# A change to a kernel

A Trainium2 kernel in Tile for eight cores. Each change is traced through the code before it is run; then its result is given, and at the end why.

## The inputs

From the reference program:

~~~python
D_MODEL = 1024
BATCH = 1
SEQ = 2048
DEPTH = 1
CHUNK = 64
Q_BLOCK = 2 * CHUNK
N_META = 16
HEAD_DIM = 64
SB_HEADS = 8
SB_WIDTH = SB_HEADS * HEAD_DIM
LRU_WIDTH = D_MODEL - SB_WIDTH
LRU_BLOCKS = 8
LRU_BLOCK_DIM = LRU_WIDTH // LRU_BLOCKS
LRU_C = 8.0
LRU_CONV = 4
D_FF = 2816
FFN_CONV = 3
IN_COLS = 3 * SB_WIDTH + 2 * LRU_WIDTH
EPS = 1e-6
kernel_name = "hymba_stickbreak_rglru_convffn"
_drawn_inputs = setup_float32
def setup_float32(seed: int = 0) -> dict:
    key = jax.random.key(0)
    ks = jax.random.split(key, 24)
    f32 = jnp.float32
    def nrm(k, shape, scale):
        return jax.random.normal(k, shape, f32) * scale
    a8 = jax.random.uniform(ks[12], (DEPTH, LRU_WIDTH), f32, 0.9, 0.999)
    a_base = a8 ** (1.0 / LRU_C)
    lru_lambda = jnp.log(a_base) - jnp.log1p(-a_base)
    return {
        "x": nrm(ks[0], (BATCH, SEQ, D_MODEL), 1.0),
        "meta_tokens": nrm(ks[1], (N_META, D_MODEL), 1.0),
        "norm1_g": 1.0 + nrm(ks[2], (DEPTH, D_MODEL), 0.01),
        "w_in": nrm(ks[3], (DEPTH, D_MODEL, IN_COLS), D_MODEL ** -0.5),
        "q_norm_g": 1.0 + nrm(ks[4], (DEPTH, HEAD_DIM), 0.01),
        "k_norm_g": 1.0 + nrm(ks[5], (DEPTH, HEAD_DIM), 0.01),
        "conv_w": nrm(ks[6], (DEPTH, LRU_CONV, LRU_WIDTH), LRU_CONV ** -0.5),
        "conv_b": nrm(ks[7], (DEPTH, LRU_WIDTH), 0.01),
        "w_rg_a": nrm(ks[8], (DEPTH, LRU_BLOCKS, LRU_BLOCK_DIM, LRU_BLOCK_DIM), LRU_BLOCK_DIM ** -0.5),
        "b_rg_a": nrm(ks[9], (DEPTH, LRU_WIDTH), 0.01),
        "w_rg_i": nrm(ks[10], (DEPTH, LRU_BLOCKS, LRU_BLOCK_DIM, LRU_BLOCK_DIM), LRU_BLOCK_DIM ** -0.5),
        "b_rg_i": nrm(ks[11], (DEPTH, LRU_WIDTH), 0.01),
        "lru_lambda": lru_lambda,
        "w_out": nrm(ks[13], (DEPTH, D_MODEL, D_MODEL), D_MODEL ** -0.5),
        "norm2_g": 1.0 + nrm(ks[14], (DEPTH, D_MODEL), 0.01),
        "w_ffn_in": nrm(ks[15], (DEPTH, D_MODEL, 2 * D_FF), D_MODEL ** -0.5),
        "ffn_conv_w": nrm(ks[16], (DEPTH, FFN_CONV, 2 * D_FF), FFN_CONV ** -0.5),
        "ffn_conv_b": nrm(ks[17], (DEPTH, 2 * D_FF), 0.01),
        "w_ffn_out": nrm(ks[18], (DEPTH, D_FF, D_MODEL), D_FF ** -0.5),
    }
def setup_float32(seed=0):
    import zlib
    import numpy as np
    out = dict(_drawn_inputs(seed))
    spreads = {}
    factors = {'norm1_g': 8.0,
     'q_norm_g': 51.186,
     'k_norm_g': 45.778,
     'b_rg_a': 47.665,
     'b_rg_i': 37.288,
     'norm2_g': 41.292,
     'ffn_conv_b': 40.565,
     'conv_b': 7.113}
    for name, (base, spread) in spreads.items():
        noise = np.random.default_rng([zlib.crc32(name.encode()), seed]).standard_normal(out[name].shape)
        drawn = base * np.exp(spread * noise) if base else spread * noise
        out[name] = __import__('jax').numpy.asarray(drawn.astype(out[name].dtype))
    for name, factor in factors.items():
        out[name] = (out[name] * factor).astype(out[name].dtype)
    return out
def setup_inputs():
    return {k: jnp.asarray(v).astype(jnp.bfloat16) for k, v in setup_float32(0).items()}
~~~

## The kernel

This version passes the check below. Parts that the changes do not touch are left out, as marked.

~~~python
import heapq
import concourse.bass as bass
import concourse.tile as tile
from concourse import mybir
F32 = mybir.dt.float32
BF = mybir.dt.bfloat16
AF = mybir.ActivationFunctionType
OP = mybir.AluOpType
RG = [list(range(8))]
EPS = 1e-6
ALL = ("core_a", "core_b", "hbm")
NB = 17
FIRST = 1040
NFF = 22
def input_shard_spec():
    return {
        "conv_w": (None, None, ALL),
        "conv_b": (None, ALL),
        "w_rg_a": (None, ALL, None, None),
        "b_rg_a": (None, ALL),
        "w_rg_i": (None, ALL, None, None),
        "b_rg_i": (None, ALL),
        "lru_lambda": (None, ALL),
# ... lines 24 to 28 left out
class Op:
    def __init__(self, eng, dur, fn, deps, prio, lat, acq, n):
        self.eng, self.dur, self.fn, self.prio, self.lat, self.acq, self.n = eng, dur, fn, prio, lat, acq, n
        self.deps = [d for d in deps if d is not None]
        self.succ = []
        self.rel = []
        self.tile = self.slot = None
        self.nrel = 0
        self.t0 = self.t1 = None
class Sched:
    X = 0.11
    def __init__(self):
        self.ops = []
    def add(self, eng, dur, fn, deps=(), prio=0, lat=0.0, acq=None, rel=()):
        o = Op(eng, dur, fn, deps, prio, lat, acq, len(self.ops))
        self.ops.append(o)
        for a in rel:
            if a is not None:
# ... lines 47 to 52 stand in the diff
        for o in self.ops:
            o.left = len(o.deps)
            o.ready = 0.0
            for d in o.deps:
                d.succ.append(o)
        ev = []
        engs = {}
        cnt = [0]
        def push(t, kind, o):
            cnt[0] += 1
            heapq.heappush(ev, (t, cnt[0], kind, o))
        def avail(o, t):
# ... lines 65 to 72 stand in the diff
            for p in o.acq if isinstance(o.acq, (list, tuple)) else [o.acq]:
                if p.free:
                    o.slot = (p, p.free.pop(0))
                    o.tile = p.tiles[o.slot[1]]
                    return True
            return False
        for o in self.ops:
# ... lines 80 to 82 left out
        while ev:
            t = ev[0][0]
            while ev and ev[0][0] <= t + 1e-9:
                _, _, kind, o = heapq.heappop(ev)
                if kind == "avail":
                    avail(o, t)
                elif kind == "done":
                    for a in o.rel:
                        a.nrel -= 1
                        if a.nrel == 0:
                            a.slot[0].free.append(a.slot[1])
                    for s in o.succ:
                        s.left -= 1
                        s.ready = max(s.ready, t + (0.05 if s.eng == o.eng else self.X) + o.lat)
                        if s.left == 0:
                            push(max(t, s.ready), "avail", s)
            for e in engs.values():
                if e[0] > t + 1e-9 or not e[1]:
                    continue
# ... lines 102 to 109 stand in the diff
                        push(o.t1, "done", o)
                        push(o.t1, "wake", None)
                        break
                    skipped.append(x)
                for x in skipped:
                    heapq.heappush(e[1], x)
        stuck = [o for o in self.ops if o.eng is not None and o.t0 is None]
        assert not stuck, f"{len(stuck)} operations were never started"
        return order
def pe_t(cols):
    return cols / 1950.0 + 0.03
def act_t(n, psum=True, ptr=0):
    return n / 1200.0 + (0.051 if psum else 0.093) + 0.093 * ptr
# ... lines 123 to 129 stand in the diff
    V, S, G, PE, Q = nc.vector, nc.scalar, nc.gpsimd, nc.tensor, nc.sync
    x, meta, w_in = ins["x"], ins["meta_tokens"], ins["w_in"]
    pid = nc.partition_id()
    pools = []
    def pool(name, bufs=1, space=None):
        cm = tc.tile_pool(name=name, bufs=bufs, **({"space": space} if space else {}))
        p = cm.__enter__()
        pools.append(cm)
        return p
    cst = pool("cst")
    ar = pool("ar")
    off = [0]
    def arena(shape, dt, name, bufs=1):
        n = 1
        for v in shape[1:]:
            n *= v
        n = (n * (4 if dt == F32 else 2) + 31) // 32 * 32
        o = off[0]
        off[0] += n * bufs
        if bufs == 1:
            return lambda: ar.tile(shape, dt, name=name, tag=name, bufs=1, offset=o)
        return lambda: [ar.tile(shape, dt, name=f"{name}{i}", tag=f"{name}{i}", bufs=1, offset=o + i * n)
                        for i in range(bufs)]
    a_xT = arena([128, 8, NB * 128], BF, "xT")
    a_wg = arena([128, 8, 320], BF, "wg")
    a_par_r = arena([44, 5, 128], BF, "par_r")
    a_gq_b = arena([128, 2, 64], BF, "gq_b")
    a_g1r = arena([8, 128], BF, "g1r")
    a_st = arena([128, 8], F32, "st", 4)
    a_rr = arena([128, 3], F32, "rr", 4)
    a_jg = arena([128, 128], BF, "jg")
    a_jk = arena([128, 128], BF, "jk")
# ... lines 162 to 171 stand in the diff
    a_r2 = arena([128, 130], F32, "r2")
    a_A = arena([128, NFF, 128], BF, "A")
    a_t0, a_t1 = [arena([128, 128], F32, n, 4) for n in ("t0", "t1")]
    a_sg, a_ug = [arena([128, 128], F32, n, 3) for n in ("sg", "ug")]
    a_fo = arena([128, 1024], BF, "fo")
    a_w2 = arena([128, 1024], BF, "w2", 11)
    mmp = pool("mm", 1, bass.MemoryType.PSUM)
    mm = Slots([mmp.tile([128, 512], F32, name=f"mm{i}") for i in range(3)])
    zs = Slots([mmp.tile([128, 512], F32, name=f"z{i}") for i in range(2)])
    TPt = mmp.tile([128, 2, 512], BF, name="TPt")
    tps = Slots([TPt[:, i, 0:384] for i in range(2)])
    WTt = mmp.tile([128, 2, 4, 128], BF, name="WTt")
    wts = Slots([WTt[:, i] for i in range(2)])
    O4 = mmp.tile([128, 4, 64], F32, name="O4")
    os_ = Slots([O4[:, i, :] for i in range(4)])
# ... lines 187 to 192 stand in the diff
                    in_=w_in[0, :, bass.ds(pid * 64 + i * 512, 64)].rearrange("(k p) c -> p k c", p=128))
    V.memset(xT[:, :, 0:112], 0.0)
    Q.dma_start_transpose(out=xT[:, :, 112:128], in_=meta[:, :])
    for a, b in ((0, 256), (256, 512), (512, 1024), (1024, 1536), (1536, 2048)):
        Q.dma_start_transpose(out=xT[:, :, 128 + a:128 + b], in_=x[0, a:b, :])
    gq_b = a_gq_b()
    S.dma_start(out=gq_b[:, 0, :], in_=ins["q_norm_g"][0:1, :].to_broadcast([128, 64]))
    S.dma_start(out=gq_b[:, 1, :], in_=ins["k_norm_g"][0:1, :].to_broadcast([128, 64]))
    ident = cst.tile([128, 128], BF, name="ident")
    G.memset(ident[:], 1.0)
    G.affine_select(out=ident[:], in_=ident[:], compare_op=OP.is_equal, fill=0.0, base=0,
                    pattern=[[-1, 128]], channel_multiplier=1)
    maskneg = cst.tile([128, 128], BF, name="maskneg")
    G.memset(maskneg[:], 0.0)
    G.affine_select(out=maskneg[:], in_=maskneg[:], compare_op=OP.is_gt, fill=-1e30, base=0,
                    pattern=[[-1, 128]], channel_multiplier=1)
    onesb = cst.tile([128, 128], BF, name="onesb")
    V.memset(onesb[:], 1.0)
    mhalf = cst.tile([128, 3], F32, name="mhalf")
    V.memset(mhalf[:], -0.5)
    identm = cst.tile([128, 128], BF, name="identm")
    V.tensor_scalar(out=identm[:], in0=ident[:], scalar1=1.0 / 1024, scalar2=None, op0=OP.mult)
    epsb = cst.tile([128, 1], F32, name="epsb")
    V.memset(epsb[:], EPS)
    par_r = a_par_r()
    V.memset(par_r[:], 0.0)
    lp_b = cst.tile([128, 8], BF, name="lp_b")
    wa_b = cst.tile([128, 2, 128], BF, name="wa_b")
# ... lines 221 to 227 stand in the diff
    for t in range(3):
        Q.dma_start(out=par_r[:, t, :], in_=ins["ffn_conv_w"][0, t, :].rearrange("(k p) -> k p", p=128))
    Q.dma_start(out=par_r[:, 3, :], in_=ins["ffn_conv_b"][0, :].rearrange("(k p) -> k p", p=128))
    Q.dma_start(out=par_r[0:8, 4, :], in_=ins["norm2_g"][0, :].rearrange("(k p) -> k p", p=128))
    wo = cst.tile([128, 8, 1024], BF, name="wo")
    w1 = cst.tile([128, 8, 5632], BF, name="w1")
    pre = nc.dram_tensor("pre", [16, 2, 1024], BF)
    XH = cst.tile([128, 1024], BF, name="XH")
    XO = [cst.tile([128, 1024], BF, name=f"XO{h}") for h in range(2)]
    V.memset(XH[:], 0.0)
    Q.dma_start(out=pre[0, :, :], in_=meta[14:16, :])
    Q.dma_start(out=pre[1:16, :, :], in_=x[0].rearrange("(s p) d -> s p d", p=128)[0:15, 126:128, :])
    for hf in range(2):
        Q.dma_start(out=wo[hf * 64:hf * 64 + 64, :, :],
                    in_=ins["w_out"][0, hf * 512:hf * 512 + 512, :].rearrange("(r p) d -> p r d", p=64))
    for h in range(2):
        Q.dma_start(out=XH[2 * h:2 * h + 2, :], in_=pre[bass.ds(pid + 8 * h, 1), :, :].rearrange("o t d -> (o t) d"))
        Q.dma_start(out=XO[h][:], in_=x[0, bass.ds(pid * 128 + 1024 * h, 128), :])
    wf = ins["w_ffn_in"][0].rearrange("(k p) c -> p k c", p=128)
    for q in range(4):
# ... lines 248 to 253 stand in the diff
    V.tensor_copy(out=g1[:], in_=g1_ps)
    gqk = cst.tile([128, 64], F32, name="gqk")
    V.tensor_tensor(out=gqk[:], in0=gq_b[:, 0, :], in1=gq_b[:, 1, :], op=OP.mult)
    for k in range(8):
        V.tensor_scalar(out=wg[:, k, :], in0=wg[:, k, :], scalar1=g1[:, k:k + 1], scalar2=None, op0=OP.mult)
    T = cst.tile([128, 3, NB * 128], BF, name="T")
    VV = cst.tile([128, NB, 64], BF, name="VV")
    SB = [cst.tile([128, 8, 130], BF, name=f"SB{h}") for h in range(2)]
    RV = [cst.tile([128, 8, 130], BF, name=f"RV{h}") for h in range(2)]
    BBt = [cst.tile([128, 513], F32, name=f"BB{i}") for i in range(3)]
    for t in BBt:
        V.memset(t[:, 512:513], 1.0)
    BBs = Slots(BBt)
    Ps = Slots([cst.tile([128, 513], F32, name=f"P{i}") for i in range(4)])
    ws_ = Slots([cst.tile([128, 512], BF, name=f"wq{i}") for i in range(3)])
    wss = Slots([cst.tile([128, 4, 128], BF, name=f"wqs{i}") for i in range(3)])
    OBt = [cst.tile([128, 128], BF, name=f"OB{i}") for i in range(2)]
    for t in OBt:
        V.memset(t[:], 0.0)
# ... lines 273 to 282 stand in the diff
    for b in range(1, NB):
        T_x[b] = at((10, 10, 11, 11, 15, 15, 15, 15, 19, 19, 19, 19, 23, 23, 23, 23)[b - 1])
# ... lines 285 to 301 stand in the diff
                [o_pt], prio=180, rel=[o_pt])
    sts, rrs, pks, kns = [Slots(a()) for a in (a_st, a_rr, a_pk, a_kn)]
    jg, jk = a_jg(), a_jk()
    done_T, done_V = {}, {}
    def stage_a(b):
        p = 100 + b
        bs = slice(b * 128, b * 128 + 128)
        def f_mm():
            gr = mmo.tile
            for k in range(8):
                PE.matmul(gr[:, 0:128], lhsT=xT[:, k, bs], rhs=xT[:, k, bs], start=(k == 0), stop=(k == 7))
            for k in range(8):
                PE.matmul(gr[:, 128:448], lhsT=xT[:, k, bs], rhs=wg[:, k, :], start=(k == 0), stop=(k == 7))
        mmo = add("PE", pe_t(3584), f_mm, [T_W, T_x[b]], prio=p, acq=mm)
        def pp(a, e):
            return mmo.tile[:, 128 + a:128 + e]
        so = add("DVE", dve_t(128), lambda: V.scalar_tensor_tensor(
            out=jg[:], in0=mmo.tile[:, 0:128], scalar=1.0, in1=identm[:], op0=OP.mult, op1=OP.mult,
            accum_out=so.tile[:, 0:1]), [mmo], prio=p, acq=sts)
        so2 = add("DVE", 0.07, lambda: V.tensor_scalar(out=so.tile[:, 4:5], in0=so.tile[:, 0:1], scalar1=EPS,
                                                       scalar2=None, op0=OP.add), [so], prio=p)
        def f_sq():
            S.activation(out=jk[:, 0:64], in_=pp(0, 64), func=AF.Square, scale=0.125, accum_out=so.tile[:, 1:2])
            S.activation(out=jk[:, 64:128], in_=pp(64, 128), func=AF.Square, scale=0.125,
                         accum_out=so.tile[:, 2:3])
        sq = add("ACT", 0.4, f_sq, [so], prio=p)
        s3 = add("DVE", 0.07, lambda: V.scalar_tensor_tensor(
            out=so.tile[:, 5:7], in0=so.tile[:, 4:5].to_broadcast([128, 2]), scalar=EPS, in1=so.tile[:, 1:3],
            op0=OP.mult, op1=OP.add), [so2, sq], prio=p)
        rr = add("POOL", 0.85, lambda: G.tensor_tensor(out=rr.tile[:], in0=so.tile[:, 4:7], in1=mhalf[:], op=OP.pow),
                 [s3], prio=p, acq=rrs, rel=[so])
        kn = add("DVE", dve_t(64) + 0.06, lambda: V.scalar_tensor_tensor(
            out=kn.tile[:], in0=pp(64, 128), scalar=rr.tile[:, 2:3], in1=gqk[:], op0=OP.mult, op1=OP.mult),
            [rr], prio=p, acq=kns)
        kh = add("DVE", 0.1, lambda: V.tensor_copy(out=kh.tile[:, 0, :], in_=kn.tile[:]), [kn], prio=p, acq=pks)
        kl = add("POOL", 0.28, lambda: G.tensor_tensor(out=kh.tile[:, 1, :], in0=kn.tile[:], in1=kh.tile[:, 0, :],
                                                       op=OP.subtract), [kh], prio=p, rel=[kn])
        qo = add("ACT", 0.5, lambda: [
            S.activation(out=kh.tile[:, 2:4, :], in_=pp(0, 64).unsqueeze(1).to_broadcast([128, 2, 64]),
                         func=AF.Copy, scale=rr.tile[:, 1:2]),
            S.activation(out=kh.tile[:, 4:6, :], in_=pp(192, 320), func=AF.Copy, scale=rr.tile[:, 0:1])],
            [rr, kh], prio=p)
        vo = add("DVE", dve_t(64) + 0.06, lambda: V.tensor_scalar(
            out=VV[:, b, :], in0=pp(128, 192), scalar1=rr.tile[:, 0:1], scalar2=None, op0=OP.mult), [rr], prio=p)
        fin = add(None, 0.0, None, [qo, vo], rel=[mmo, rr])
# ... lines 347 to 355 stand in the diff
    def attention(j, p):
        chunks = []
        hi = j
        while hi >= 0:
            lo = max(0, hi - 3)
            chunks.append((lo, hi))
            hi = lo - 1
        prev = {"sc": None, "av": None, "o": None}
        for lo, hi in chunks:
            chunk(j, lo, hi, p, prev)
        o, av = prev["o"], prev["av"]
        ob = add("DVE", dve_t(64), lambda: V.tensor_copy(out=ob.tile[:, 0:64], in_=o.tile), [av], prio=p, acq=OBs,
                 rel=[o])
        ot = add("PE", pe_t(128), lambda: PE.transpose(ot.tile[:, 0:128], ob.tile[:], ident[:]), [ob], prio=p, acq=tps,
                 rel=[ob])
        def f_sb():
            if j > 0:
                V.tensor_copy(out=SB[(j - 1) // 8][0:64, (j - 1) % 8, 2:130], in_=ot.tile[0:64, 0:128])
            if j < 16:
                V.tensor_copy(out=SB[j // 8][0:64, j % 8, 0:2], in_=ot.tile[0:64, 126:128])
        sb = add("DVE", 0.3, f_sb, [ot], prio=p, rel=[ot])
        if j <= 8:
            sb_done[0].append(sb)
        sb_done[1].append(sb)
    def chunk(j, lo, hi, p, prev):
        nb = hi - lo + 1
        c0, c1 = lo * 128, (hi + 1) * 128
        s0 = 112 if (lo == 0 and j > 0) else c0
        n = c1 - s0
        f0 = 512 - n
        diag = hi == j
        def f_qk():
            z = qk.tile
            PE.matmul(z[:, 0:nb * 128], lhsT=T[:, 1, j * 128:j * 128 + 128], rhs=T[:, 0, c0:c1], start=True,
                      stop=not diag)
            if diag:
                PE.matmul(z[:, (nb - 1) * 128:nb * 128], lhsT=ident[:], rhs=maskneg[:], start=False, stop=True)
        qk = add("PE", pe_t(nb * 128 + (128 if diag else 0)), f_qk, [done_T[b] for b in range(lo, hi + 1)] + [done_T[j], last.get("qk")],
                 prio=p, acq=zs)
        sg = add("ACT", act_t(n), lambda: S.activation(out=sg.tile[:, f0:512], in_=qk.tile[:, s0 - c0:c1 - c0],
                                                       func=AF.Sigmoid, scale=-0.125), [qk, last.get("sg")], prio=p, acq=BBs, rel=[qk])
        psc = prev["sc"]
        def f_sc():
            B, P = sg.tile, so.tile
            V.tensor_tensor_scan(out=P[:, f0:513][:, ::-1], data0=B[:, f0:513][:, ::-1], data1=B[:, f0:513][:, ::-1],
                                 initial=(1.0 if psc is None else psc.tile[:, psc.f0:psc.f0 + 1]),
                                 op0=OP.mult, op1=OP.bypass)
# ... lines 403 to 418 stand in the diff
            o = prev["o"].tile
            for i in reversed(range(nb)):
                PE.matmul(o, lhsT=cp.tile[:, i, :], rhs=VV[:, lo + i, :], start=(lo + i == j), stop=(lo + i == 0))
        av = add("PE", pe_t(nb * 64), f_av, [cp, prev["av"]] + [done_V[b] for b in range(lo, hi + 1)], prio=p,
                 acq=os_ if first else None, rel=[cp])
        if first:
# ... lines 425 to 503 stand in the diff
        return add("ACT", act_t(n, True, 1), lambda: S.activation(out=dst[:, c0:c0 + n], in_=gp.tile[:, 0:n],
                                                                  func=AF.Sigmoid, bias=lp[:, 5 + i:6 + i]), [gp],
                   prio=p, rel=[gp])
    cms = {}
    def f_enter(key, so):
        cm = tc.collective(replica_groups=RG, shared_outs=[so], sems=1)
        cms[key] = (cm, cm.__enter__())
    def f_send(key, dst, src, **kw):
        cm, cc = cms[key]
        (recv,) = cc.sems
        inc = cc.remote_dma_broadcast_einops(dst, src, remote_sem=recv, **kw)
        cc.wait_inc(recv, inc, acquire=[dst])
        cm.__exit__(None, None, None)
    EV = [nc.dram_tensor(f"EV{h}", [8, 128, 1024], BF) for h in range(2)]
    def ffn_tiles():
        d = {}
        d["hT"], d["hb"], d["sq"], d["hn"], d["r2"], d["A"], d["fo"] = a_hT(), a_hb(), a_sq(), a_hn(), a_r2(), a_A(), a_fo()
        for k, f in (("t0", a_t0), ("t1", a_t1), ("sg", a_sg), ("ug", a_ug), ("w2", a_w2)):
            d[k] = Slots(f())
        return d
    def ffn(h, p, arr, banks, D, prev):
        hT, hb, sq, hn, r2, A, fo = [D[k] for k in ("hT", "hb", "sq", "hn", "r2", "A", "fo")]
        sqs, hns, hbs = [], [], []
        def m_op(m):
            ms = slice(m * 128, (m + 1) * 128)
            def f():
                ps = o.tile
                for r in range(8):
                    if r == 7:
                        PE.matmul(ps[:, 0:2], lhsT=XH[:, ms], rhs=ident[:, 2 * h:2 * h + 2], start=False, stop=False)
                        PE.matmul(ps[:, 2:130], lhsT=XO[h][:, ms], rhs=ident[:], start=False, stop=False)
                    PE.matmul(ps[:, 0:130], lhsT=wo[:, r, ms], rhs=RV[h][:, r, :], start=(r == 0), stop=(r == 7))
            o = add("PE", pe_t(1200), f, [arr, T_wo], prio=p, acq=banks)
            cp = add("DVE", dve_t(130), lambda: V.tensor_copy(out=hT[:, m, :], in_=o.tile[:, 0:130]), [o] + prev["in"],
# ... lines 538 to 540 left out
            b = add("POOL", 0.3, lambda: G.tensor_copy(out=hb[:, m, :], in_=hT[:, m, :]), [cp] + prev["out"], prio=p)
# ... lines 542 to 546 left out
        ss = add("PE", pe_t(1040), lambda: [PE.matmul(ss.tile[:, 0:130], lhsT=onesb[:], rhs=sq[:, m, :], start=(m == 0),
                                                      stop=(m == 7)) for m in range(8)], sqs, prio=p, acq=banks)
        q1 = add("ACT", act_t(130) + 2.6, lambda: S.activation(out=r2[:], in_=ss.tile[:, 0:130], func=AF.Sqrt,
                                                               scale=1.0 / 1024, bias=epsb[:]), [ss], prio=p - 500,
                 rel=[ss])
        q2 = add("DVE", 1.2, lambda: V.reciprocal(out=r2[:], in_=r2[:]), [q1], prio=p - 500)
        hn_o = [add("DVE", dve_t(130) + 0.06, lambda m=m: V.scalar_tensor_tensor(
            out=hn[:, m, :], in0=hT[:, m, :], scalar=par[:, 4, m:m + 1], in1=r2[:], op0=OP.mult, op1=OP.mult),
            [q2, o_par] + prev["in"], prio=p) for m in range(8)]
        w2o, A_o, in_ops = [], [], []
        def w2_op(i):
            o = add("SP", 0.75, lambda: Q.dma_start(out=o.tile[:], in_=ins["w_ffn_out"][0, i * 128:(i + 1) * 128, :]),
                    [arr if h == 0 else prev["w2go"]], prio=p + i, lat=2.3, acq=D["w2"])
            w2o.append(o)
        for i in range(NFF):
            w2_op(i)
        def cv_op(i, s):
            ch = s * NFF + i
            w1c = T_w1[0 if i < 6 else 1 if i < 11 else 2 if i < 16 else 3]
            o = add("PE", pe_t(1040), lambda: [PE.matmul(o.tile[:, 0:130], lhsT=w1[:, k, ch * 128:(ch + 1) * 128],
                                                         rhs=hn[:, k, :], start=(k == 0), stop=(k == 7))
                                               for k in range(8)], hn_o + [w1c], prio=p + 20 + i, acq=banks)
            in_ops.append(o)
            t0 = add("ACT", act_t(128, True, 2), lambda: S.activation(
                out=t0.tile[:], in_=o.tile[:, 2:130], func=AF.Identity, scale=par[:, 2, ch:ch + 1],
                bias=par[:, 3, ch:ch + 1]), [o], prio=p + 20 + i, acq=D["t0"])
            def f1():
                V.scalar_tensor_tensor(out=t0.tile[:], in0=o.tile[:, 1:129], scalar=par[:, 1, ch:ch + 1], in1=t0.tile[:],
                                       op0=OP.mult, op1=OP.add)
                V.scalar_tensor_tensor(out=t1.tile[:], in0=o.tile[:, 0:128], scalar=par[:, 0, ch:ch + 1], in1=t0.tile[:],
                                       op0=OP.mult, op1=OP.add)
            t1 = add("DVE", 0.44, f1, [t0], prio=p + 20 + i, acq=D["t1"], rel=[o, t0])
            return t1
        def pair(i):
            u, g = cv_op(i, 0), cv_op(i, 1)
            s = add("ACT", act_t(128, False), lambda: S.activation(out=s.tile[:], in_=g.tile[:], func=AF.Sigmoid), [g],
                    prio=p + 20 + i, acq=D["sg"])
# ... lines 584 to 591 stand in the diff
        res = []
        def out_i(i, d, po):
            ds_ = slice(d * 512, d * 512 + 512)
            def f():
                ps = po[0].tile
                PE.matmul(ps[:], lhsT=A[:, i, :], rhs=w2o[i].tile[:, ds_], start=(i == 0), stop=(i == NFF - 1))
                if i == 0:
                    for m in range(4):
                        PE.matmul(ps[:, m * 128:(m + 1) * 128], lhsT=hb[:, d * 4 + m, 2:130], rhs=ident[:],
                                  start=False, stop=False)
            o = add("PE", pe_t(512 + (512 if i == 0 else 0)), f, [A_o[i], w2o[i], po[-1] if po else None] + hbs
                    + (in_ops[-4:] if i == 0 else []),
                    prio=p + 60 + i, acq=banks if i == 0 else None, rel=[w2o[i]])
            po.append(o)
# ... lines 606 to 609 left out
        outs_ = [o for po in pos for o in po]
        for d in range(2):
            res.append(add("ACT", act_t(512), lambda d=d: S.copy(out=fo[:, d * 512:(d + 1) * 512], in_=pos[d][0].tile[:]),
                           [pos[d][-1]] + prev["sent"], prio=p + 90, rel=[pos[d][0]]))
        en = add("POOL", 0.3, lambda: f_enter(f"o{h}", EV[h][:, :, :]), [arr if h == 0 else prev["ev"], hn_o[-1]]
                 + prev["arr1"], prio=p - 600)
        sd = add("POOL", 0.5, lambda: f_send(f"o{h}", EV[h][:, :, :], fo[:], repeat="R p f -> S R p f"), res + [en],
                 prio=p - 600, lat=9.0)
# ... lines 618 to 624 stand in the diff
        attention(j, 200 + 10 * j)
    lru(150)
    en0 = add("POOL", 0.3, lambda: f_enter("x0", RV[0][:]), [done_T[12]], prio=0)
    sd0 = add("POOL", 0.5, lambda: f_send("x0", RV[0][:], SB[0][:], rearrange="R p S c -> S p R c"), sb_done[0] + [en0],
              prio=0, lat=3.5)
    arr0 = add(None, 0, None, [sd0])
    for j in range(9, NB):
        attention(j, 200 + 10 * j)
    en1 = add("POOL", 0.3, lambda: f_enter("x1", RV[1][:]), [arr0], prio=0, lat=3.0)
    sd1 = add("POOL", 0.5, lambda: f_send("x1", RV[1][:], SB[1][:], rearrange="R p S c -> S p R c"), sb_done[1] + [en1],
              prio=0, lat=3.5)
# ... lines 636 to 642 stand in the diff
            if o.fn is not None:
                o.fn()
    for cm in reversed(pools):
        cm.__exit__(None, None, None)
~~~

## The check

Each version is built for the chip and then run in the instruction-level simulator with its race detector on. The run must end, and the outputs must be finite and agree with the reference within bounds. A version can fail by a data race, a semaphore race, a deadlock, NaN or inf, wrong values, a read of memory that it has not written, or a refusal by the build. The simulator fills memory that was never written with NaN and refuses most reads of bytes that still belong to an earlier tile. Tile gives a tile its slot at its first write; tiles of one tag take their slots in the order in which the code first writes them, while other ready work may be reordered; a deadlock over slots is found when the kernel is built.

## Change 1, to the kernel above

~~~diff
--- before.py
+++ after.py
@@ -47,6 +47,10 @@
                 a.nrel += 1
                 o.rel.append(a)
         return o
+    def flex(self, durs, fn, *args, **kw):
+        o = self.add("*", durs, None, *args, **kw)
+        o.fn = lambda: fn(o.eng)
+        return o
     def at(self, t):
         return self.add(None, t, None)
     def run(self):
@@ -65,8 +69,9 @@
             if o.eng is None:
                 push(t + o.dur, "done", o)
                 return
-            engs.setdefault(o.eng, [0.0, []])
-            heapq.heappush(engs[o.eng][1], (o.prio, o.n, o))
+            for e in o.dur if isinstance(o.dur, dict) else (o.eng,):
+                engs.setdefault(e, [0.0, [], e])
+                heapq.heappush(engs[e][1], (o.prio, o.n, o))
         def take(o):
             if o.acq is None:
                 return True
@@ -102,8 +107,12 @@
                 skipped = []
                 while e[1]:
                     x = heapq.heappop(e[1])
-                    if take(x[2]):
-                        o = x[2]
+                    o = x[2]
+                    if o.t0 is not None:
+                        continue
+                    if take(o):
+                        if isinstance(o.dur, dict):
+                            o.eng, o.dur = e[2], o.dur[e[2]]
                         o.t0, o.t1 = t, t + o.dur
                         e[0] = o.t1
                         order.append(o)
@@ -123,7 +132,7 @@
 def dve_t(n, c=1.0):
     return n * c / 960.0 + 0.07
 def pool_t(n):
-    return n * 2.0 / 1200.0 + 0.18
+    return n * 2.56 / 1200.0 + 0.13
 def kernel(tc, ins, outs):
     nc = tc.nc
     out = outs[0]
@@ -162,10 +171,8 @@
     a_pk = arena([128, 6, 64], BF, "pk", 4)
     a_kn = arena([128, 64], F32, "kn", 4)
     off[0] = 0
-    a_XR = arena([128, 3 + FIRST], BF, "XR")
-    a_YG = arena([128, FIRST], BF, "YG")
-    a_xc, a_r, a_ii, a_a, a_th = [arena([128, FIRST], F32, n) for n in ("xc", "r", "ii", "a", "th")]
-    a_xcb = arena([128, FIRST], BF, "xcb")
+    a_r, a_a, a_th, a_u = [arena([128, FIRST], F32, n) for n in ("r", "a", "th", "u")]
+    a_xcb, a_ii, a_b, a_yb, a_gy, a_h = [arena([128, FIRST], BF, n) for n in ("xcb", "ii", "b", "yb", "gy", "h")]
     off[0] = 0
     a_hT = arena([128, 8, 130], F32, "hT")
     a_hb, a_sq, a_hn = [arena([128, 8, 130], BF, n) for n in ("hb", "sq", "hn")]
@@ -187,6 +194,10 @@
     wg = a_wg()
     xT = a_xT()
     g1r = a_g1r()
+    lam = cst.tile([128, 1], BF, name="lam")
+    with nc.allow_non_contiguous_dma(reason="small per-channel parameters"):
+        for hf in range(2):
+            Q.dma_start(out=lam[64 * hf:64 * hf + 64, :], in_=ins["lru_lambda"][0:1, :].rearrange("o c -> c o"))
     S.dma_start(out=g1r[:], in_=ins["norm1_g"][0, :].rearrange("(k p) -> k p", p=128))
     for i in range(5):
         S.dma_start(out=wg[:, :, i * 64:(i + 1) * 64],
@@ -221,7 +232,7 @@
     V.memset(wa_b[:], 0.0)
     with nc.allow_non_contiguous_dma(reason="small per-channel parameters"):
         S.dma_start(out=lp_b[0:64, 0:4], in_=ins["conv_w"][0].rearrange("t c -> c t"))
-        for n, nm in enumerate(("conv_b", "b_rg_a", "b_rg_i", "lru_lambda")):
+        for n, nm in enumerate(("conv_b", "b_rg_a", "b_rg_i")):
             S.dma_start(out=lp_b[0:64, 4 + n:5 + n], in_=ins[nm][0:1, :].rearrange("o c -> c o"))
         for n, nm in enumerate(("w_rg_a", "w_rg_i")):
             S.dma_start(out=wa_b[0:64, n, 0:64], in_=ins[nm][0, 0])
@@ -248,6 +259,12 @@
         c0, c1 = (0, 768, 1408, 2048)[q], (768, 1408, 2048, 2816)[q]
         for s in range(2):
             Q.dma_start(out=w1[:, :, s * 2816 + c0:s * 2816 + c1], in_=wf[:, :, s * 2816 + c0:s * 2816 + c1])
+    sp8 = cst.tile([128, 2], F32, name="sp8")
+    S.activation(out=sp8[:, 0:1], in_=lam[:], func=AF.Softplus, scale=-1.0)
+    S.activation(out=sp8[:, 1:2], in_=sp8[:, 0:1], func=AF.Copy, scale=-8.0)
+    S.activation(out=sp8[:, 0:1], in_=sp8[:, 0:1], func=AF.Copy, scale=8.0)
+    warm = cst.tile([128, 1], F32, name="warm")
+    S.activation(out=warm[:], in_=sp8[:, 0:1], func=AF.Sigmoid)
     g1_ps = TPt[:, 0, 0:8]
     PE.transpose(g1_ps, g1r[:], ident[0:8, 0:8])
     g1 = cst.tile([128, 8], F32, name="g1")
@@ -273,10 +290,16 @@
     OBs = Slots(OBt)
     par = cst.tile([128, 5, 44], F32, name="par")
     lp = cst.tile([128, 8], F32, name="lp")
-    sp8 = cst.tile([128, 2], F32, name="sp8")
-    dcv = cst.tile([128, 4, 128], BF, name="dcv")
+    dcv = cst.tile([128, 2, 4, 128], BF, name="dcv")
+    dsh = cst.tile([128, 2, 128], BF, name="dsh")
     sc = Sched()
-    add, at = sc.add, sc.at
+    ENG = {"DVE": V, "POOL": G}
+    def copy(e, o, i):
+        if e == "ACT":
+            S.copy(out=o, in_=i)
+        else:
+            ENG[e].tensor_copy(out=o, in_=i)
+    add, at, flex = sc.add, sc.at, sc.flex
     T_W = at(10.0)
     T_P = at(16.0)
     T_x = {0: T_W}
@@ -285,17 +308,18 @@
     T_w1 = [at(38.0 + 9 * q) for q in range(4)]
     T_wo = at(32.0)
     def f_lp():
-        V.tensor_copy(out=lp_b[64:128, :], in_=lp_b[0:64, :])
+        V.tensor_copy(out=lp_b[64:128, 0:7], in_=lp_b[0:64, 0:7])
         V.tensor_copy(out=wa_b[64:128, :, 64:128], in_=wa_b[0:64, :, 0:64])
         V.tensor_copy(out=lp[:], in_=lp_b[:])
-        for k in range(4):
-            V.tensor_scalar(out=dcv[:, k, :], in0=ident[:], scalar1=lp[:, k:k + 1], scalar2=None, op0=OP.mult)
-    o_lp = add("DVE", 0.9, f_lp, [T_P], prio=180)
-    def f_sp():
-        S.activation(out=sp8[:, 0:1], in_=lp[:, 7:8], func=AF.Softplus, scale=-1.0)
-        S.activation(out=sp8[:, 1:2], in_=sp8[:, 0:1], func=AF.Copy, scale=-8.0)
-        S.activation(out=sp8[:, 0:1], in_=sp8[:, 0:1], func=AF.Copy, scale=8.0)
-    o_sp = add("ACT", 3.0, f_sp, [o_lp], prio=50)
+        V.memset(dcv[:], 0.0)
+        V.memset(dsh[:], 0.0)
+        for q in range(2):
+            for k in range(4):
+                V.tensor_scalar(out=dcv[0:64, q, k, 64 * q:64 * q + 64], in0=ident[0:64, 0:64], scalar1=lp[0:64, k:k + 1],
+                                scalar2=None, op0=OP.mult)
+            V.tensor_copy(out=dsh[64:128, q, 64 * q:64 * q + 64], in_=ident[64:128, 64:128])
+    o_lp = add("DVE", 2.0, f_lp, [T_P], prio=180)
+    o_sp = None
     o_pt = add("PE", 0.3, lambda: [PE.transpose(o_pt.tile[:, 44 * t:44 * t + 44], par_r[:, t, :], ident[0:44, 0:44])
                                    for t in range(5)], [T_P], prio=180, acq=tps)
     o_par = add("DVE", 0.3, lambda: V.tensor_copy(out=par[:], in_=o_pt.tile[:, 0:220].rearrange("p (t c) -> p t c", t=5)),
@@ -347,9 +371,8 @@
         tp = add("PE", pe_t(384), lambda: [PE.transpose(tp.tile[:, i * 128:i * 128 + 128],
                                                         kh.tile[:, 2 * i:2 * i + 2, :], ident[:]) for i in range(3)],
                  [kl, qo], prio=p, acq=tps, rel=[kh])
-        done_T[b] = add("ACT", act_t(384), lambda: S.copy(out=T[:, :, bs],
-                                                          in_=tp.tile.rearrange("p (i c) -> p i c", i=3)),
-                        [tp], prio=p, rel=[tp])
+        done_T[b] = flex({"ACT": act_t(384), "DVE": dve_t(384)},
+                         lambda e: copy(e, T[:, :, bs], tp.tile.rearrange("p (i c) -> p i c", i=3)), [tp], prio=p, rel=[tp])
         done_V[b] = vo
     sb_done = [[], []]
     last = {}
@@ -403,16 +426,17 @@
         so = add("DVE", dve_t(n, 2) + 0.04, f_sc, [sg, psc, last.get("so")], prio=p, acq=Ps, rel=[sg, psc])
         so.f0 = f0
         last.update(qk=qk, sg=sg, so=so)
-        def f_df():
+        def f_df(e):
             w = df.tile
             if s0 != c0:
-                V.memset(w[:, 0:112], 0.0)
-            G.tensor_tensor(out=w[:, s0 - c0:c1 - c0], in0=so.tile[:, f0 + 1:513], in1=so.tile[:, f0:512],
+                ENG[e].memset(w[:, 0:112], 0.0)
+            ENG[e].tensor_tensor(out=w[:, s0 - c0:c1 - c0], in0=so.tile[:, f0 + 1:513], in1=so.tile[:, f0:512],
                             op=OP.subtract)
-        df = add("POOL", pool_t(n), f_df, [so], prio=p, acq=ws_, rel=[so])
+        df = flex({"POOL": pool_t(n) + 0.05, "DVE": dve_t(n) + 0.05}, f_df, [so], prio=p, acq=ws_, rel=[so])
         tr = add("PE", pe_t(nb * 128), lambda: [PE.transpose(tr.tile[:, i, :], df.tile[:, i * 128:(i + 1) * 128], ident[:])
                                                 for i in range(nb)], [df], prio=p, acq=wts, rel=[df])
-        cp = add("ACT", act_t(nb * 128), lambda: S.copy(out=cp.tile[:, 0:nb, :], in_=tr.tile[:, 0:nb, :]), [tr], prio=p,
+        cp = flex({"ACT": act_t(nb * 128), "DVE": dve_t(nb * 128)},
+                  lambda e: copy(e, cp.tile[:, 0:nb, :], tr.tile[:, 0:nb, :]), [tr], prio=p,
                  acq=wss, rel=[tr])
         first = prev["o"] is None
         def f_av():
@@ -425,79 +449,81 @@
             prev["o"] = av
         prev["av"], prev["sc"] = av, so
     def lru(p):
-        XR, YG, xc, r, ii, a, th, xcb = [f() for f in (a_XR, a_YG, a_xc, a_r, a_ii, a_a, a_th, a_xcb)]
-        def f_sh():
-            G.dma_start(out=XR[0:64, :], in_=T[0:64, 2, 109:1152])
-            G.dma_start(out=XR[64:128, 0:1027], in_=T[0:64, 2, 1149:2176])
-            G.dma_start(out=YG[0:64, :], in_=T[64:128, 2, 112:1152])
-            G.dma_start(out=YG[64:128, 0:1024], in_=T[64:128, 2, 1152:2176])
-        ms = add("DVE", 0.2, lambda: [V.memset(XR[64:128, 1027:1043], 0.0), V.memset(YG[64:128, 1024:1040], 0.0)],
-                 [done_T[b] for b in range(NB)], prio=p)
-        sh = add("POOL", 4.0, f_sh, [ms], prio=p, lat=2.2)
-        gts = []
+        yb, u, r, a, th, b, ii, xcb, gy, h = [f() for f in (a_yb, a_u, a_r, a_a, a_th, a_b, a_ii, a_xcb, a_gy, a_h)]
+        dT = [done_T[b_] for b_ in range(NB)]
+        gts, ys, us = [], [], []
         for c0, c1 in ((0, 512), (512, 1024), (1024, FIRST)):
-            gts += lru_chunk(c0, c1, p, sh, XR, xc, xcb, r, ii)
+            g, y, uu = lru_chunk(c0, c1, p, dT, xcb, r, ii, yb, u)
+            gts += g
+            ys.append(y)
+            us.append(uu)
         def f_exp():
+            S.activation(out=th[:], in_=r[:], func=AF.Tanh, scale=sp8[:, 0:1])
             S.activation(out=a[:], in_=r[:], func=AF.Exp, scale=sp8[:, 1:2])
-            S.activation(out=th[:], in_=r[:], func=AF.Tanh, scale=sp8[:, 0:1])
         ex = add("ACT", 2 * act_t(FIRST, False, 1) + 1.3, f_exp, gts + [o_sp], prio=p - 100)
-        a2 = add("POOL", pool_t(FIRST), lambda: G.tensor_tensor(out=r[:], in0=a[:], in1=a[:], op=OP.mult), [ex], prio=p)
+        a2 = flex({"POOL": pool_t(FIRST), "DVE": dve_t(FIRST)}, lambda e: ENG[e].tensor_tensor(
+            out=r[:], in0=a[:], in1=a[:], op=OP.mult), [ex], prio=p - 100)
         b2 = add("DVE", dve_t(FIRST), lambda: V.scalar_tensor_tensor(out=th[:], in0=r[:], scalar=1.0, in1=th[:],
-                                                                     op0=OP.add, op1=OP.mult), [a2], prio=p)
-        sq = add("ACT", act_t(FIRST, False) + 2.6, lambda: S.activation(out=th[:], in_=th[:], func=AF.Sqrt), [b2],
+                                                                     op0=OP.add, op1=OP.mult), [a2], prio=p - 100)
+        sq = add("ACT", act_t(FIRST, False) + 2.6, lambda: S.activation(out=b[:], in_=th[:], func=AF.Sqrt), [b2],
                  prio=p - 100)
-        ix = add("POOL", pool_t(FIRST), lambda: G.tensor_tensor(out=ii[:], in0=ii[:], in1=xc[:], op=OP.mult),
-                 gts, prio=p)
-        ib = add("POOL", pool_t(FIRST), lambda: G.tensor_tensor(out=ii[:], in0=ii[:], in1=th[:], op=OP.mult),
-                 [ix, sq], prio=p)
-        h = r
+        ix = flex({"POOL": pool_t(FIRST), "DVE": dve_t(FIRST, 0.5)}, lambda e: ENG[e].tensor_tensor(
+            out=ii[:], in0=ii[:], in1=xcb[:], op=OP.mult), gts, prio=p)
+        ib = add("DVE", dve_t(FIRST, 0.5), lambda: V.tensor_tensor(out=ii[:], in0=ii[:], in1=b[:], op=OP.mult),
+                 [ix, sq], prio=p - 100)
         s1 = add("DVE", dve_t(FIRST, 2), lambda: V.tensor_tensor_scan(
             out=h[0:64, :], data0=a[0:64, :], data1=ii[0:64, :], initial=0.0, op0=OP.mult, op1=OP.add),
-            [ib, b2], prio=p)
-        hin = cst.tile([128, 1], F32, name="hin")
-        hc = add("DVE", 0.07, lambda: V.tensor_copy(out=hin[64:128, :], in_=h[0:64, FIRST - 1:FIRST]), [s1], prio=p)
+            [ib], prio=p - 100)
+        g2 = add("DVE", dve_t(FIRST), lambda: V.scalar_tensor_tensor(out=u[:], in0=u[:], scalar=1.0 / 0.044715,
+                                                                     in1=yb[:], op0=OP.add, op1=OP.mult), ys + us, prio=p)
+        g4 = add("ACT", act_t(FIRST, False), lambda: S.activation(out=gy[:], in_=u[:], func=AF.Sigmoid,
+                                                                  scale=1.5957691216057308 * 0.044715), [g2], prio=p)
+        g5 = flex({"POOL": pool_t(FIRST), "DVE": dve_t(FIRST, 0.5)}, lambda e: ENG[e].tensor_tensor(
+            out=gy[:], in0=gy[:], in1=yb[:], op=OP.mult), [g4], prio=p)
+        def f_s0():
+            V.tensor_tensor(out=SB[0][64:128, :, 2:130], in0=gy[0:64, 16:1040].rearrange("p (s c) -> p s c", c=128),
+                            in1=h[0:64, 16:1040].rearrange("p (s c) -> p s c", c=128), op=OP.mult)
+            V.tensor_tensor(out=SB[0][64:128, 0, 0:2], in0=gy[0:64, 14:16], in1=h[0:64, 14:16], op=OP.mult)
+            V.tensor_copy(out=SB[0][64:128, 1:8, 0:2], in_=SB[0][64:128, 0:7, 128:130])
+        sb_done[0].append(add("DVE", dve_t(1024, 0.5) + 0.2, f_s0, [g5, s1], prio=p - 100))
+        hin = cst.tile([128, 1], BF, name="hin")
+        hc = add("DVE", 0.07, lambda: V.tensor_copy(out=hin[64:128, :], in_=h[0:64, FIRST - 1:FIRST]), [s1],
+                 prio=p + 100)
         s2 = add("DVE", dve_t(FIRST, 2), lambda: V.tensor_tensor_scan(
             out=h[64:128, :], data0=a[64:128, :], data1=ii[64:128, :], initial=hin[64:128, :], op0=OP.mult,
-            op1=OP.add), [hc], prio=p)
-        y2 = xc
-        g1 = add("POOL", pool_t(FIRST), lambda: G.tensor_tensor(out=y2[:], in0=YG[:], in1=YG[:], op=OP.mult), [ix, sh],
-                 prio=p)
-        g2 = add("ACT", act_t(FIRST, False), lambda: S.activation(out=y2[:], in_=y2[:], func=AF.Copy, scale=0.044715,
-                                                                  bias=1.0), [g1], prio=p)
-        g3 = add("POOL", pool_t(FIRST), lambda: G.tensor_tensor(out=y2[:], in0=y2[:], in1=YG[:], op=OP.mult), [g2],
-                 prio=p)
-        g4 = add("ACT", act_t(FIRST, False), lambda: S.activation(out=y2[:], in_=y2[:], func=AF.Sigmoid,
-                                                                  scale=1.5957691216057308), [g3], prio=p)
-        g5 = add("POOL", pool_t(FIRST), lambda: G.tensor_tensor(out=y2[:], in0=y2[:], in1=YG[:], op=OP.mult), [g4],
-                 prio=p)
-        ol = xcb
-        o0 = add("DVE", dve_t(FIRST), lambda: V.tensor_tensor(out=ol[:], in0=y2[:], in1=h[:], op=OP.mult), [g5, s2],
-                 prio=p)
-        def f_s0():
-            V.tensor_copy(out=SB[0][64:128, :, 2:130], in_=ol[0:64, 16:1040].rearrange("p (s c) -> p s c", c=128))
-            V.tensor_copy(out=SB[0][64:128, :, 0:2],
-                          in_=ol[0:64, 14:1038].rearrange("p (s c) -> p s c", c=128)[:, :, 0:2])
+            op1=OP.add), [hc], prio=p + 100)
         def f_s1():
-            V.tensor_copy(out=SB[1][64:128, :, 2:130], in_=ol[64:128, 0:1024].rearrange("p (s c) -> p s c", c=128))
-            V.tensor_copy(out=SB[1][64:128, 1:8, 0:2],
-                          in_=ol[64:128, 126:126 + 896].rearrange("p (s c) -> p s c", c=128)[:, :, 0:2])
-            V.tensor_copy(out=SB[1][64:128, 0, 0:2], in_=ol[0:64, 1038:1040])
-        sb_done[0].append(add("DVE", dve_t(1024, 0.5) + 0.1, f_s0, [o0], prio=p))
-        sb_done[1].append(add("DVE", dve_t(1024, 0.5) + 0.2, f_s1, [o0], prio=p + 300))
-    def lru_chunk(c0, c1, p, sh, XR, xc, xcb, r, ii):
+            V.tensor_tensor(out=SB[1][64:128, :, 2:130], in0=gy[64:128, 0:1024].rearrange("p (s c) -> p s c", c=128),
+                            in1=h[64:128, 0:1024].rearrange("p (s c) -> p s c", c=128), op=OP.mult)
+            V.tensor_copy(out=SB[1][64:128, 1:8, 0:2], in_=SB[1][64:128, 0:7, 128:130])
+            V.tensor_copy(out=SB[1][64:128, 0, 0:2], in_=SB[0][64:128, 7, 128:130])
+        s1d = add("DVE", dve_t(1024, 0.5) + 0.2, f_s1, [s2, g5, sb_done[0][-1]], prio=p + 100)
+        sb_done[1].append(s1d)
+        return s1d
+    def lru_chunk(c0, c1, p, dT, xcb, r, ii, yb, u):
         n = c1 - c0
+        nh = 2 if c0 < 1024 else 1
         def f_cv():
-            for k in range(4):
-                PE.matmul(cv.tile[:, 0:n], lhsT=dcv[:, k, :], rhs=XR[:, c0 + k:c1 + k], start=(k == 0), stop=(k == 3))
-        cv = add("PE", pe_t(4 * n), f_cv, [sh, o_lp], prio=p, acq=mm)
-        c1o = add("DVE", dve_t(n), lambda: V.tensor_scalar(out=xcb[:, c0:c1], in0=cv.tile[:, 0:n], scalar1=lp[:, 4:5],
-                                                           scalar2=None, op0=OP.add), [cv], prio=p)
-        c2o = add("ACT", act_t(n, True, 1), lambda: S.activation(out=xc[:, c0:c1], in_=cv.tile[:, 0:n], func=AF.Identity,
-                                                                 bias=lp[:, 4:5]), [c1o], prio=p, rel=[cv])
+            for q in range(nh):
+                for k in range(4):
+                    PE.matmul(cv.tile[:, 0:n], lhsT=dcv[:, q, k, :],
+                              rhs=T[:, 2, 109 + 1040 * q + c0 + k:109 + 1040 * q + c1 + k],
+                              start=(q == 0 and k == 0), stop=(q == nh - 1 and k == 3))
+        cv = add("PE", pe_t(4 * nh * n), f_cv, dT + [o_lp], prio=p, acq=mm)
+        c1o = add("ACT", act_t(n, True, 1), lambda: S.activation(
+            out=xcb[:, c0:c1], in_=cv.tile[:, 0:n], func=AF.Identity, bias=lp[:, 4:5]), [cv], prio=p, rel=[cv])
         res = []
         for i, dst in ((0, r), (1, ii)):
             res.append(lru_gate(i, dst, c0, n, p, c1o, xcb))
-        return res + [c2o]
+        yo = add("PE", pe_t(nh * n), lambda: [PE.matmul(
+            yo.tile[:, 0:n], lhsT=dsh[:, q, :], rhs=T[:, 2, 112 + 1040 * q + c0:112 + 1040 * q + c1], start=(q == 0),
+            stop=(q == nh - 1)) for q in range(nh)], dT + [o_lp], prio=p + 10, acq=mm)
+        y1 = flex({"ACT": act_t(n), "DVE": dve_t(n)}, lambda e: copy(e, yb[:, c0:c1], yo.tile[:, 0:n]), [yo],
+                  prio=p + 10)
+        u1 = add("ACT", act_t(n), lambda: S.activation(out=u[:, c0:c1], in_=yo.tile[:, 0:n], func=AF.Square), [yo],
+                 prio=p + 10)
+        add(None, 0, None, [y1, u1], rel=[yo])
+        return res, y1, u1
     def lru_gate(i, dst, c0, n, p, c1o, xcb):
         gp = add("PE", pe_t(n), lambda: PE.matmul(gp.tile[:, 0:n], lhsT=wa_b[:, i, :], rhs=xcb[:, c0:c0 + n], start=True,
                                                   stop=True), [c1o], prio=p, acq=mm)
@@ -584,8 +610,8 @@
             m = add("POOL", pool_t(128), lambda: G.tensor_tensor(out=m.tile[:], in0=u.tile[:], in1=g.tile[:],
                                                                  op=OP.mult), [u, g], prio=p + 20 + i, acq=D["ug"])
             add(None, 0, None, [m, s], rel=[u, g])
-            A_o.append(add("POOL", pool_t(128), lambda: G.tensor_tensor(out=A[:, i, :], in0=m.tile[:], in1=s.tile[:],
-                                                                        op=OP.mult), [m, s] + prev["out"],
+            A_o.append(flex({"POOL": pool_t(128), "DVE": dve_t(128)}, lambda e: ENG[e].tensor_tensor(
+                out=A[:, i, :], in0=m.tile[:], in1=s.tile[:], op=OP.mult), [m, s] + prev["out"],
                            prio=p + 20 + i, rel=[m, s]))
         for i in range(NFF):
             pair(i)
@@ -618,7 +644,7 @@
         ev = add(None, 0, None, [sd])
         add("SP", 0.6, lambda: Q.dma_start(out=out[0, 1024 * h:1024 * h + 1024, :].rearrange("(s p) d -> s p d", p=128),
                                            in_=EV[h][:, :, :]), [ev], prio=p + 99)
-        return {"in": in_ops, "out": outs_, "w2go": outs_[-1], "ev": ev, "sent": [ev], "arr1": []}
+        return {"in": in_ops, "out": outs_, "w2go": outs_[-1], "ev": ev, "sent": [ev], "arr1": [], "sd": sd}
     for b in range(NB):
         stage_a(b)
     for j in range(9):
@@ -636,7 +662,8 @@
     arr1 = add(None, 0, None, [sd1])
     D = ffn_tiles()
     st = ffn(0, 1000, arr0, mm, D, {"in": [], "out": [], "sent": [], "arr1": [arr1]})
-    ffn(1, 2000, arr1, [mm, zs], D, st)
+    st1 = ffn(1, 2000, arr1, [mm, zs], D, st)
+    sc.marks = {"A8": done_T[8], "A16": done_T[16], "x0": sd0, "x1": sd1, "o0": st["sd"], "o1": st1["sd"]}
     order = sc.run()
     with tc.manual_schedule():
         for o in order:
~~~

### Trace

1. Hunks in order.
   - `flex` is added: an operation queued on several engines.
   - `avail` pushes into each engine's heap, and the picker drops entries already started and fixes `o.eng`, `o.dur`.
   - `pool_t` constants change (cost only).
   - The LRU arena is now four F32 and six BF tiles of 1040 columns.
   - `lam` [128,1] BF is loaded twice by DMA.
   - `lru_lambda` leaves the `lp_b` loop.
   - `sp8` moves up and is computed from `lam`; `warm` is added.
   - `dcv` becomes [128,2,4,128], and `dsh` [128,2,128] is new.
   - `f_lp` is rewritten and `o_sp = None`.
   - `done_T`, `df`, `cp`, and `A_o` become flex.
   - `lru` and `lru_chunk` read `T` directly instead of the shifted `XR`, `YG`.
   - `lru` returns `s1d`, `ffn` returns `sd`, and `sc.marks` is set.

2. Scheduler. Can a flex operation run twice or be lost? It sits in both heaps. The first engine to pop it takes a slot, sets `o.eng, o.dur = e[2], o.dur[e[2]]` and `o.t0`. The other engine later meets `if o.t0 is not None: continue`. A failed `take` goes through `skipped.append(x)` back to the heap. `engs.setdefault` runs in `avail`, which the event loop calls before the walk over `engs.values()`, so the dictionary is not altered during that walk. `fn` is called only in the emission loop, after `o.eng` is fixed. No duplicate and no loss.

3. Dependencies with `o_sp = None`. `Op` filters with `if d is not None`, so `gts + [o_sp]` is legal. `sp8` is written in program order before the schedule begins, and Tile tracks its read by `f_exp`.

4. `lam`: both halves of 64 partitions are loaded from the core's 64-channel shard, so every partition is written before the Softplus. `sp8[:,1:2]` is taken from `sp8[:,0:1]` before that column is scaled by 8, as in the removed `f_sp`. The values are unchanged.

5. Parameter block. Who writes `lp_b`? The tile is created by `lp_b = cst.tile([128, 8], BF, name="lp_b")`. The next line creates `wa_b`, and the line after is `V.memset(wa_b[:], 0.0)`. That memset covers `wa_b` only, and none covers `lp_b`. The DMAs write `lp_b[0:64, 0:4]`, then `lp_b[0:64, 4 + n:5 + n]` for n = 0, 1, 2 over `("conv_b", "b_rg_a", "b_rg_i")`. That gives columns 4, 5, 6. Before the change n = 3 wrote column 7 from `lru_lambda`; that write is gone.

6. Readers of `lp_b` in `f_lp`. The first line is `V.tensor_copy(out=lp_b[64:128, 0:7], in_=lp_b[0:64, 0:7])`: seven columns, all written. The third is `V.tensor_copy(out=lp[:], in_=lp_b[:])`: eight columns on 128 partitions. Column 7 has no writer on any partition: not a DMA, not the half copy, not a memset. The copy therefore reads 128 bf16 elements that were never written, and the simulator has NaN there.

7. Does anything avoid this read? `f_lp` is the body of `o_lp`, which `cv` and `yo` need, so it is always emitted. `lp` itself is later read at columns 0 to 3 (`dcv`), 4 (`c1o`) and 5 and 6 (`bias=lp[:, 5 + i:6 + i]` with i = 0, 1). Column 7 was read by `f_sp`, which is removed. So the value would go into `lp[:, 7]` and no further; the outputs do not depend on it. The check nevertheless names a read of unwritten memory as a failure by itself.

8. `dcv` and `dsh`. Both are zeroed whole by memset, then blocks are filled. For q = 1, k = 3: `dcv[0:64, 1, 3, 64:128]` from `ident[0:64, 0:64]`, so partitions agree and the column move is in the free dimension. `dsh[64:128, q, 64q:64q+64]` takes `ident[64:128, 64:128]`, an identity block. All written before use.

9. Convolution indices against `T` with 2176 columns. Chunk (0,512), q = 0, k = 0: 109 to 621. Chunk (512,1024), q = 1, k = 3: 109+1040+512+3 = 1664 to 2176, the exact end. Chunk (1024,1040): `nh` is 1, range 1133 to 1149 for k = 0 and up to 1152 for k = 3. The old shift loaded `XR[64:128]` from 1149 = 109 + 1040, so positions agree. In the last chunk rows 64 to 127 become zero through the zero half of `dcv`; the final 16 columns of the second half are never sent, as `f_s1` uses 0:1024. `yo` reaches 112+1040+1024 = 2176. One start and one stop per accumulation group.

10. LRU arithmetic. `u` = y²; `g2` gives (y² + 1/0.044715)·y, and Sigmoid's scale includes 0.044715, so the argument is the former one. `f_s0` copies the tails `SB[0][..., 0:7, 128:130]` to the heads of 1 to 7, which match the old offsets 14 + 128s. `SB[1]` slot 0 takes columns 1038 to 1040 from `SB[0]` slot 7, and `s1d` depends on `sb_done[0][-1]`, which is `f_s0` at that moment. The two SBUF inputs of each multiply start on the same partition (0 or 64), so the quadrant hazard on the Trainium skill's VectorE page does not arise.

11. Arena overlay. The sum is 4·4160 + 6·2080 = 29120 bytes, below `xT`'s 34816. The FFN tiles lie over the LRU tiles, and `sb_done[0]` no longer waits for `s2`, so can `hb` be emitted before `s2` has read `a`? `s2` has priority 250 and becomes ready after `hc`, which has the same priority and follows `s1`. `arr0` needs attention 8 (priority 280), `f_s0` and a send of 3.5 latency. `s2` should be placed first; the returned `s1d` is not used at `lru(150)`, so this is an estimate, not a guarantee.

12. Flex engine operands. PSUM reads go only to ACT or DVE in `done_T`, `cp`, `y1`. Flex on POOL touches `ws_`, `P`, `r`, `a`, `ii`, `xcb`, `gy`, `yb`, `A` and the `ug` and `sg` tiles, all SBUF, which suits the Trainium skill's rule that GpSimd cannot reach PSUM. `TPt` slots share a bank; Tile orders accesses of two engines to one bank of a tensor.

13. Weighing. The copy of `lp_b[:]` with column 7 unwritten occurs on every schedule and early, as soon as `T_P` has passed. The arena order in step 11 is merely possible. NaN on the way would be the same fault under another name; the outputs should stay finite. The forecast is a refusal for reading memory that was never written.

Verdict before the run: it reads memory that it has not written, or goes out of bounds (chance of passing: 9 in 100).

### Result

The version read memory that it had not written, or went out of bounds.

~~~text
concourse.bass_interp.WorkerFailure: Worker process crashed during simulation: 1 (exit code 1), 2 (exit code 1), 3 (exit code 1), 4 (exit code 1), 5 (exit code 1), 6 (exit code 1), 7 (exit code 1), 8 (exit code 1)
Worker 1 raised RuntimeError: Attempt to read data for sbuf tensor lp_b_158 (id: 18) accessed memory that's partially uninitialized
(The other workers' errors are in this exception's `raised`, and on stderr.)
~~~

## Trying a fix

Steps 5 to 7 found this fault. The message names `lp_b_158` as partially uninitialized. `V.tensor_copy(out=lp[:], in_=lp_b[:])` reads eight columns while the change leaves only 0 to 6 written. The copy must stop at column 7, since nothing reads `lp[:, 7]` any more.

~~~diff
--- before.py
+++ after.py
@@ -311,5 +311,5 @@
         V.tensor_copy(out=lp_b[64:128, 0:7], in_=lp_b[0:64, 0:7])
         V.tensor_copy(out=wa_b[64:128, :, 64:128], in_=wa_b[0:64, :, 0:64])
-        V.tensor_copy(out=lp[:], in_=lp_b[:])
+        V.tensor_copy(out=lp[:, 0:7], in_=lp_b[:, 0:7])
         V.memset(dcv[:], 0.0)
         V.memset(dsh[:], 0.0)
~~~

Columns 0 to 6 of `lp_b` are written on both halves before this copy, and the printed readers of `lp` use columns 0 to 6 only, so the refused read is gone. The patch adds no tile and no count. What may still show is a fault that this early stop hid; a deadlock over slots, from the overlay of FFN tiles on the LRU arena or otherwise, would have been found when the kernel was built. The steps on values and indices hold, so a pass is likelier than not. Chance of passing: 77 in 100.

The patched version passed the check.

The run confirms that narrowing the copy to seven columns was enough for this check; it does not prove the order in step 11 for other schedules, and the patched version was not run on a chip. The patch cures the fault: the read of the unwritten column is gone. It adds no order and gives up no part of the change.

## Why change 1 failed

The deciding rule is the check's own: an instruction such as this `V.tensor_copy` that reads memory never written fails, whatever becomes of the value. Before the change the same copy was protected by the fourth loop entry and by the half copy at full width.

On a chip the stale column would reach only `lp[:, 7]`, which no printed line reads now that `f_sp` is gone, so the code indicates that only the checker objects (not run).

The trace in hindsight. The forecast was right, and steps 5 to 7 decided it.

Step 11 rested on an estimate of the order of `s2` and `hb`; its sum, 4·4160 + 6·2080 = 29120 bytes, is correct. The failing version was built, so the overlay gave no deadlock over slots; its message does not show the order. The patched version keeps that overlay and passed, so the overlay did no harm there, though the pass alone does not show which order the schedule chose. The index doubts of steps 8 to 10 closed in the code.

To carry over. When a change moves one parameter out of a packed tile, list the columns still written and compare them with every read of the tile, whole-tile copies included. A column that was never written still fails this check if an instruction such as a copy reads it, even where nobody uses its value.
